# Attention weights times V: a full-fp32 product for some off-diagonal blocks, V kept resident in fp32; FFN up-projection re-tiled into five equal PSUM windows

A Trainium2 kernel in raw Bass, reviewed for correctness before it was run.

## The reference

~~~python
import jax, jax.numpy as jnp
from jax import lax
import numpy as np
D_MODEL = 1024
BATCH = 1
SEQ = 2048
DEPTH = 1
DEC_BATCH = 1
DEC_SEQ = 32
PAST_LEN = 1024
CHUNK = 64
D_MIX = D_MODEL
ML_HEADS = 4
ML_DIM = 128
ML_WIDTH = ML_HEADS * ML_DIM
SB_HEADS = 8
SB_DIM = 64
SB_WIDTH = SB_HEADS * SB_DIM
Q_BLOCK = 128
D_FF = 2816
CONV_W = 3
EPS = 1e-6
SPLIT_SIZES = (ML_WIDTH, ML_WIDTH, ML_WIDTH, ML_WIDTH, ML_HEADS, ML_HEADS, SB_WIDTH, SB_WIDTH, SB_WIDTH)
D_IN = 4 * ML_WIDTH + 2 * ML_HEADS + 3 * SB_WIDTH
kernel_name = "hymba_mlstm_stickbreaking_convffn_step"
def rmsnorm(x, w):
    xf = x.astype(jnp.float32)
    y = xf * lax.rsqrt(jnp.mean(xf * xf, axis=-1, keepdims=True) + EPS)
    return (y * w.astype(jnp.float32)).astype(x.dtype)
def adaln(c, w_ada, b_ada):
    mod = jax.nn.silu(c) @ w_ada + b_ada
    return jnp.split(mod[:, None, :], 6, axis=-1)
def split_proj(proj):
    idx, acc = [], 0
    for s in SPLIT_SIZES[:-1]:
        acc += s
        idx.append(acc)
    return jnp.split(proj, idx, axis=-1)
def mlstm_chunk(state, inp):
    C, n, m = state
    q, k, v, ig, lf = inp
    L = q.shape[2]
    b = jnp.cumsum(lf, axis=-1)
    causal = jnp.tril(jnp.ones((L, L), dtype=bool))
    d_log = jnp.where(causal, b[..., :, None] - b[..., None, :] + ig[..., None, :], -jnp.inf)
    inter = b + m[..., None]
    m_t = jnp.maximum(inter, jnp.max(d_log, axis=-1))
    w_intra = jnp.exp(d_log - m_t[..., None])
    w_inter = jnp.exp(inter - m_t)
    s = jnp.einsum('bhtd,bhsd->bhts', q, k) * w_intra
    num = w_inter[..., None] * jnp.einsum('bhtd,bhde->bhte', q, C) + jnp.einsum('bhts,bhse->bhte', s, v)
    den = w_inter * jnp.einsum('bhtd,bhd->bht', q, n) + jnp.sum(s, axis=-1)
    h = num / jnp.maximum(jnp.abs(den), jnp.exp(-m_t))[..., None]
    b_last = b[..., -1]
    w_k = b_last[..., None] - b + ig
    m_new = jnp.maximum(b_last + m, jnp.max(w_k, axis=-1))
    decay = jnp.exp(b_last + m - m_new)
    wk = jnp.exp(w_k - m_new[..., None])
    C_new = decay[..., None, None] * C + jnp.einsum('bhs,bhsd,bhse->bhde', wk, k, v)
    n_new = decay[..., None] * n + jnp.einsum('bhs,bhsd->bhd', wk, k)
    return (C_new, n_new, m_new), h
def mlstm_prompt(q, k, v, ig, lf):
    B, H, T, _ = q.shape
    nc = T // CHUNK
    def to_chunks(t):
        return jnp.moveaxis(t.reshape(t.shape[:2] + (nc, CHUNK) + t.shape[3:]), 2, 0)
    init = (jnp.zeros((B, H, ML_DIM, ML_DIM), jnp.float32),
            jnp.zeros((B, H, ML_DIM), jnp.float32),
            jnp.zeros((B, H), jnp.float32))
    state, h = lax.scan(mlstm_chunk, init, (to_chunks(q), to_chunks(k), to_chunks(v), to_chunks(ig), to_chunks(lf)))
    h = jnp.moveaxis(h, 0, 2).reshape(B, H, T, ML_DIM)
    return h, state
def stick_breaking_block(q, k, v, q_pos, k_pos):
    z = jnp.einsum('bhtd,bhsd->bhts', q, k).astype(jnp.float32) * (SB_DIM ** -0.5)
    mask = k_pos[None, :] < q_pos[:, None]
    log_beta = jnp.where(mask, jax.nn.log_sigmoid(z), -jnp.inf)
    log_1m = jnp.where(mask, jax.nn.log_sigmoid(-z), 0.0)
    rest = lax.cumsum(log_1m, axis=3, reverse=True) - log_1m
    a = jnp.exp(log_beta + rest)
    return jnp.einsum('bhts,bhsd->bhtd', a.astype(v.dtype), v)
def sb_prompt(q, k, v):
    B, H, T, d = q.shape
    nb = T // Q_BLOCK
    qb = jnp.moveaxis(q.reshape(B, H, nb, Q_BLOCK, d), 2, 0)
    k_pos = jnp.arange(T)
    def one_block(args):
        q_blk, start = args
        return stick_breaking_block(q_blk, k, v, start + jnp.arange(Q_BLOCK), k_pos)
    o = lax.map(one_block, (qb, jnp.arange(nb) * Q_BLOCK))
    return jnp.moveaxis(o, 0, 2).reshape(B, H, T, d)
def conv_ffn(h, conv_state, w_up, w_conv, b_conv, w_down):
    u = h @ w_up
    T = u.shape[1]
    padded = jnp.concatenate([conv_state.astype(u.dtype), u], axis=1)
    uc = sum(padded[:, j:j + T] * w_conv[j] for j in range(CONV_W)) + b_conv
    a, g = jnp.split(uc, 2, axis=-1)
    out = (jax.nn.silu(a) * g) @ w_down
    return out, padded[:, -(CONV_W - 1):]
def trunk_layer(x, c, p, ml_state=None, k_past=None, v_past=None, conv_state=None):
    B, T, _ = x.shape
    sh1, sc1, g1, sh2, sc2, g2 = adaln(c, p['w_ada'], p['b_ada'])
    h = rmsnorm(x, p['norm1_w']) * (1 + sc1) + sh1
    mq, mk, mv, mo, mi, mf, sq, sk, sv = split_proj(h @ p['w_in'])
    def heads(t, nh):
        return t.reshape(B, T, nh, -1).transpose(0, 2, 1, 3).astype(jnp.float32)
    q_a = heads(mq, ML_HEADS)
    k_a = heads(mk, ML_HEADS) * (ML_DIM ** -0.5)
    v_a = heads(mv, ML_HEADS)
    ig = (mi + p['b_ig']).astype(jnp.float32).transpose(0, 2, 1)
    lf = jax.nn.log_sigmoid((mf + p['b_fg']).astype(jnp.float32)).transpose(0, 2, 1)
    if ml_state is None:
        h_cell, ml_new = mlstm_prompt(q_a, k_a, v_a, ig, lf)
    else:
        st = tuple(s.astype(jnp.float32) for s in ml_state)
        ml_new, h_cell = mlstm_chunk(st, (q_a, k_a, v_a, ig, lf))
    h_cell = rmsnorm(h_cell.transpose(0, 2, 1, 3), p['ml_norm_w']).reshape(B, T, ML_WIDTH).astype(x.dtype)
    y_a = h_cell * jax.nn.sigmoid(mo)
    q_b = rmsnorm(sq.reshape(B, T, SB_HEADS, SB_DIM), p['sb_q_norm_w'])
    k_rows = rmsnorm(sk.reshape(B, T, SB_HEADS, SB_DIM), p['sb_k_norm_w'])
    v_rows = sv.reshape(B, T, SB_HEADS, SB_DIM)
    if k_past is None:
        o_b = sb_prompt(q_b.transpose(0, 2, 1, 3), k_rows.transpose(0, 2, 1, 3), v_rows.transpose(0, 2, 1, 3))
    else:
        P = k_past.shape[1]
        k_all = jnp.concatenate([k_past.astype(k_rows.dtype), k_rows], axis=1).transpose(0, 2, 1, 3)
        v_all = jnp.concatenate([v_past.astype(v_rows.dtype), v_rows], axis=1).transpose(0, 2, 1, 3)
        o_b = stick_breaking_block(q_b.transpose(0, 2, 1, 3), k_all, v_all, P + jnp.arange(T), jnp.arange(P + T))
    y_b = rmsnorm(o_b.transpose(0, 2, 1, 3).reshape(B, T, SB_WIDTH), p['sb_out_norm_w'])
    mix = jnp.concatenate([y_a, y_b], axis=-1) @ p['w_out']
    x = x + g1 * mix
    h2 = rmsnorm(x, p['norm2_w']) * (1 + sc2) + sh2
    if conv_state is None:
        conv_state = jnp.zeros((B, CONV_W - 1, 2 * D_FF), x.dtype)
    f_out, conv_new = conv_ffn(h2, conv_state, p['w_up'], p['w_conv'], p['b_conv'], p['w_down'])
    x = x + g2 * f_out
    return x, ml_new, k_rows, v_rows, conv_new
def setup_inputs(seed: int = 0) -> dict:
    key = jax.random.key(seed)
    ks = jax.random.split(key, 32)
    nrm = lambda k, shape: jax.random.normal(k, shape, jnp.float32)
    return {
        "x_prompt": nrm(ks[0], (BATCH, SEQ, D_MODEL)),
        "x_sample": nrm(ks[1], (DEC_BATCH, DEC_SEQ, D_MODEL)),
        "c_prompt": nrm(ks[2], (BATCH, D_MODEL)),
        "c_sample": nrm(ks[3], (DEC_BATCH, D_MODEL)),
        "state_mlstm_c": 0.1 * nrm(ks[4], (DEPTH, DEC_BATCH, ML_HEADS, ML_DIM, ML_DIM)),
        "state_mlstm_n": 0.5 * nrm(ks[5], (DEPTH, DEC_BATCH, ML_HEADS, ML_DIM)),
        "state_mlstm_m": 0.5 * nrm(ks[6], (DEPTH, DEC_BATCH, ML_HEADS)),
        "cache_sb_k": nrm(ks[7], (DEPTH, DEC_BATCH, PAST_LEN, SB_HEADS, SB_DIM)),
        "cache_sb_v": nrm(ks[8], (DEPTH, DEC_BATCH, PAST_LEN, SB_HEADS, SB_DIM)),
        "state_ffn_conv": nrm(ks[9], (DEPTH, DEC_BATCH, CONV_W - 1, 2 * D_FF)),
        "w_ada": 0.5 * D_MODEL ** -0.5 * nrm(ks[10], (DEPTH, D_MODEL, 6 * D_MODEL)),
        "b_ada": 0.01 * nrm(ks[11], (DEPTH, 6 * D_MODEL)),
        "norm1_w": 1.0 + 0.02 * nrm(ks[12], (DEPTH, D_MODEL)),
        "w_in": D_MODEL ** -0.5 * nrm(ks[13], (DEPTH, D_MODEL, D_IN)),
        "b_ig": 0.1 * nrm(ks[14], (DEPTH, ML_HEADS)),
        "b_fg": 3.0 + 0.5 * nrm(ks[15], (DEPTH, ML_HEADS)),
        "ml_norm_w": 1.0 + 0.02 * nrm(ks[16], (DEPTH, ML_HEADS, ML_DIM)),
        "sb_q_norm_w": 1.0 + 0.02 * nrm(ks[17], (DEPTH, SB_DIM)),
        "sb_k_norm_w": 1.0 + 0.02 * nrm(ks[18], (DEPTH, SB_DIM)),
        "sb_out_norm_w": 1.0 + 0.02 * nrm(ks[19], (DEPTH, SB_WIDTH)),
        "w_out": D_MIX ** -0.5 * nrm(ks[20], (DEPTH, D_MIX, D_MODEL)),
        "norm2_w": 1.0 + 0.02 * nrm(ks[21], (DEPTH, D_MODEL)),
        "w_up": D_MODEL ** -0.5 * nrm(ks[22], (DEPTH, D_MODEL, 2 * D_FF)),
        "w_conv": CONV_W ** -0.5 * nrm(ks[23], (DEPTH, CONV_W, 2 * D_FF)),
        "b_conv": 0.01 * nrm(ks[24], (DEPTH, 2 * D_FF)),
        "w_down": D_FF ** -0.5 * nrm(ks[25], (DEPTH, D_FF, D_MODEL)),
    }
def reference(x_prompt, x_sample, c_prompt, c_sample, state_mlstm_c, state_mlstm_n, state_mlstm_m,
              cache_sb_k, cache_sb_v, state_ffn_conv, w_ada, b_ada, norm1_w, w_in, b_ig, b_fg,
              ml_norm_w, sb_q_norm_w, sb_k_norm_w, sb_out_norm_w, w_out, norm2_w, w_up, w_conv,
              b_conv, w_down):
    weights = {"w_ada": w_ada, "b_ada": b_ada, "norm1_w": norm1_w, "w_in": w_in, "b_ig": b_ig,
               "b_fg": b_fg, "ml_norm_w": ml_norm_w, "sb_q_norm_w": sb_q_norm_w,
               "sb_k_norm_w": sb_k_norm_w, "sb_out_norm_w": sb_out_norm_w, "w_out": w_out,
               "norm2_w": norm2_w, "w_up": w_up, "w_conv": w_conv, "b_conv": b_conv, "w_down": w_down}
    y_p, y_s = x_prompt, x_sample
    pc, pn, pm, pk, pv, pf = [], [], [], [], [], []
    sc, sn, sm, sk, sv, sf = [], [], [], [], [], []
    for l in range(DEPTH):
        p = {name: w[l] for name, w in weights.items()}
        y_p, (c_new, n_new, m_new), k_new, v_new, f_new = trunk_layer(y_p, c_prompt, p)
        pc.append(c_new); pn.append(n_new); pm.append(m_new); pk.append(k_new); pv.append(v_new); pf.append(f_new)
        y_s, (c_new, n_new, m_new), k_new, v_new, f_new = trunk_layer(
            y_s, c_sample, p, (state_mlstm_c[l], state_mlstm_n[l], state_mlstm_m[l]),
            cache_sb_k[l], cache_sb_v[l], state_ffn_conv[l])
        sc.append(c_new); sn.append(n_new); sm.append(m_new); sk.append(k_new); sv.append(v_new); sf.append(f_new)
    return (y_p, y_s,
            jnp.stack(pc), jnp.stack(pn), jnp.stack(pm), jnp.stack(pk), jnp.stack(pv), jnp.stack(pf),
            jnp.stack(sc), jnp.stack(sn), jnp.stack(sm), jnp.stack(sk), jnp.stack(sv), jnp.stack(sf))
_drawn_inputs = setup_inputs
def setup_inputs(seed=0):
    import zlib
    import numpy as np
    out = dict(_drawn_inputs(seed))
    spreads = {}
    factors = {'cache_sb_k': 4.362,
     'b_fg': 2.693,
     'ml_norm_w': 8.0,
     'sb_q_norm_w': 8.0,
     'sb_k_norm_w': 2.823,
     'sb_out_norm_w': 8.0,
     'norm2_w': 2.784,
     'b_conv': 8.0}
    for name, (base, spread) in spreads.items():
        noise = np.random.default_rng([zlib.crc32(name.encode()), seed]).standard_normal(out[name].shape)
        drawn = base * np.exp(spread * noise) if base else spread * noise
        out[name] = __import__('jax').numpy.asarray(drawn.astype(out[name].dtype))
    for name, factor in factors.items():
        out[name] = (out[name] * factor).astype(out[name].dtype)
    return out
~~~

## The kernel before

This version passed the check below.

Parts that the change does not touch are left out, as marked.

~~~python
from contextlib import ExitStack
import numpy as np
import concourse.bass as bass
from concourse import mybir
F32 = mybir.dt.float32
F32R = mybir.dt.float32r
ACT = mybir.ActivationFunctionType
ALU = mybir.AluOpType
AX = mybir.AxisListType
P = 128
D = 1024
KD = D // P
SEQ, DEC, PAST = 2048, 32, 1024
NPT = SEQ // P
NT = NPT + 1
TOK = NT * P
MH, MD = 4, 128
SH, SD = 8, 64
W5 = 512
FF = 2816
NF = FF // P
EPS = 1e-6
FAR = -1e30
NPB = PAST // P
NMOD = 2 * KD
# ... lines 26 to 37 left out
class Kernel:
# ... lines 39 to 41 left out
    def sem(self, name):
        self.nsem += 1
        self.own.append(self.nc.alloc_semaphore(f"{name}_{self.nsem}"))
# ... lines 45 to 51 left out
    def scratch(self, name, shape, dt=F32):
        self.d[name] = self.nc.dram_tensor(name, shape, dt, kind="Internal").ap()
        return self.d[name]
def sbuf(nc, ctx, name, shape, dt=F32):
    return ctx.enter_context(nc.sbuf_tensor(name, shape, dt))
def psum(nc, ctx, name, shape):
    return ctx.enter_context(nc.psum_tensor(name, shape, F32))
def modulation(k, c):
# ... lines 60 to 63 left out
    NCH = NMOD // 4
# ... lines 65 to 163 left out
def normalise(k, c, src, scale, shift0, hH, hL, name="a"):
    nc, d = k.nc, k.d
    NX = 4
# ... lines 167 to 239 left out
def project(k, c, hH, hL, w_dram, group0, n_groups, out_dram, normed):
    nc, d = k.nc, k.d
    NB, NS, NR, NW = 5 if normed else 6, 4, 4, 11 if normed else 12
# ... lines 243 to 251 left out
    AHEAD = NW - KD
    with ExitStack() as s:
# ... lines 254 to 295 left out
        def _(act):
# ... lines 297 to 311 left out
            def std(g, t):
                act.wait_ge(reduced, g * NT + t + 1)
                nc.scalar.activation(nst[:, t % 2, 1], nst[:, t % 2, 0], ACT.Sqrt, bias=c["eps"][:],
                                     scale=1.0 / SD).then_inc(std_ready, 1)
            def take_turned(n):
                act.wait_ge(turned, n + 1)
                at_least(act, turn_stored[n % 2], 16 * (n // 2))
                nc.scalar.activation(xT[:, n % 2], pT[:], ACT.Copy).then_inc(turn_taken, 1)
            def group(g, last, first=False):
                for t in range(NT):
                    if normed and g * NT + t >= 2:
# ... lines 323 to 342 left out
        def _(pool):
            if normed:
                pool.dma_start(nw[:], d["sb_norms"]).then_inc(norm_in, 16)
            def store_turned(n):
                g, t = n // NT, n % NT
                pool.wait_ge(turn_taken, n + 1)
                dst = d["qk_T"][g, :, :, t * P:(t + 1) * P].rearrange("(j a) e t -> (a e) j t", a=2)
                pool.dma_start(dst, xT[:, n % 2]).then_inc(turn_stored[n % 2], 16)
            def split_low(g, kk):
                pool.wait_ge(w_high, g * KD + kk + 1)
# ... lines 353 to 375 left out
        if normed:
            @block.vector
            def _(dve):
                dve.wait_ge(norm_in, 16)
                nc.vector.tensor_scalar(nw[:, 0], nw[:, 0], SD ** -0.5, None, ALU.mult).then_inc(q_scaled, 1)
                dve.wait_ge(q_scaled, 1)
                with dve.Fori(0, n_groups) as g:
# ... lines 383 to 435 left out
def project_gates(k, c, hH, hL):
# ... lines 437 to 440 left out
    with ExitStack() as s:
# ... lines 442 to 454 left out
        def _(dve):
# ... lines 456 to 459 left out
            for n, (a, w) in enumerate(spans):
                dve.wait_ge(summed, n + 1)
                nc.vector.tensor_copy(out[:, a:a + w], acc[:, n, 0:w]).then_inc(taken, 1)
        @block.tensor
        def _(pe):
# ... lines 465 to 471 left out
LEADS = dict(A=-1, E=2, L=2, LO=0, SP=1, B=3, AL=-2, z=4, av=-3)
def attention(k, c):
    nc, d = k.nc, k.d
    NG = SEQ // W5
    steps = [(T, b) for T in reversed(range(NG)) for b in reversed(range(4 * T + 4))]
    N = len(steps)
    NZ, R = 5, 4
# ... lines 479 to 482 left out
        "exponent_ready", "a_ready", "a_high", "a_low", "av_done", "o_taken", "o_folded", "fold_taken", "softplus_raw",
        "z_bounded", "operands_high", "operands_ready")
    stored = [k.sem("o_stored0"), k.sem("o_stored1")]
    with ExitStack() as s:
        Q = sbuf(nc, s, "aq", [P, 2, SEQ], F32R)
        K = sbuf(nc, s, "ak", [P, SEQ], F32R)
        V = sbuf(nc, s, "av", [P, NPT, 2, SD], F32R)
        xq = sbuf(nc, s, "axq", [P, 2, W5])
        xk = sbuf(nc, s, "axk", [P, 2, W5])
        xv = sbuf(nc, s, "axv", [P, 2, 4, SD])
        ring = {n: sbuf(nc, s, f"a{n}", [P, R, W5], dt) for n, dt in (
            ("E", F32), ("L", F32), ("SP", F32), ("SH", F32R), ("SL", F32R), ("A", F32), ("AH", F32R), ("AL", F32R),
            ("CA", F32))}
        Osb = sbuf(nc, s, "aO", [P, 2, W5])
        of = sbuf(nc, s, "aof", [P, 2, 4, SD])
        Z = psum(nc, s, "a_z", [P, NZ, W5])
        O = psum(nc, s, "a_out", [P, 2, W5])
        F = psum(nc, s, "a_fold", [P, 4, SD])
        block = s.enter_context(nc.Block())
        last = {m: T for m, (T, b) in enumerate(steps) if b == 0}
        first = {m: T for m, (T, b) in enumerate(steps) if b == 4 * T + 3}
        def cols(m):
            T, b = steps[m]
            return slice(max(0, b - 4 * T) * P, W5)
        def own(m):
            T, b = steps[m]
            return slice((b - 4 * T) * P, (b - 4 * T + 1) * P) if b >= 4 * T else None
        def at(name, m, span=None):
            return ring[name][:, m % R, span or cols(m)]
        def freed(eng, sem, h, m, depth=R):
            at_least(eng, sem, h * N + m - depth + 1)
        def pipeline(eng, ops):
            def slots(h, span, back, ahead):
                for n in span:
                    for op, lead in ops:
                        m = n + lead
                        if 0 <= m < N:
                            op(h, m)
                        elif m < 0 and back:
                            op(h - 1, m + N)
                        elif m >= N and ahead:
# ... lines 524 to 534 left out
        @block.sync
        def _(sp):
            def load(h, n):
                G = NG - 1 - n
                at_least(sp, ops_ready, h * NG + n - 1)
                for x, which in ((xq, 0), (xk, 1)):
                    src = d["qk_T"][which, bass.ds(h, 1), :, G * W5:(G + 1) * W5].rearrange("o e t -> (o e) t")
                    for half in range(2):
                        sp.dma_start(x[half * SD:(half + 1) * SD, n % 2], src).then_inc(x_in[n % 2], 16)
                sp.dma_start(xv[:, n % 2], d["proj_out"][4, G * W5:(G + 1) * W5, bass.ds(h * SD, SD)]
                             .rearrange("(b p) e -> p b e", p=P)).then_inc(x_in[n % 2], 16)
            def store(h, n):
                G = NG - 1 - n
                sp.wait_ge(fold_taken, h * NG + n + 1)
                dst = d["o_d"][bass.ds(G * W5, W5), bass.ds(h * SD, SD)].rearrange("(j p) e -> p j e", p=P)
                sp.dma_start(dst, of[:, n % 2]).then_inc(stored[n % 2], 16)
            for n in range(NG):
                load(0, n)
            with sp.Fori(0, SH - 1) as h:
# ... lines 554 to 561 left out
        def _(act):
            def E(h, m):
                act.wait_ge(z_bound, h * N + m + 1)
                nc.scalar.activation(at("E", m), at("E", m), ACT.Exp).then_inc(e_ready, 1)
            def L(h, m):
                act.wait_ge(e_ready, h * N + m + 1)
                freed(act, raw_sp, h, m)
                nc.scalar.activation(at("L", m), at("E", m), ACT.Ln, bias=1.0).then_inc(l_ready, 1)
            def A(h, m):
                act.wait_ge(z_full, h * N + m + 1)
                freed(act, al_ready, h, m)
                nc.scalar.activation(at("A", m), Z[:, m % NZ, cols(m)], ACT.Exp).then_inc(a_ready, 1)
                freed(act, av_done, h, m)
                nc.scalar.activation(at("AH", m), Z[:, m % NZ, cols(m)], ACT.Exp).then_inc(ah_ready, 1)
            def split(h, n, m=None):
                G = NG - 1 - n
                span = slice(G * W5, (G + 1) * W5)
                act.wait_ge(x_in[n % 2], 80 * (h * (NG // 2) + n // 2 + 1))
                if m is not None:
                    act.wait_ge(av_done, (h - 1) * N + m + 1)
                cp = nc.scalar.activation
                cp(K[:, span], xk[:, n % 2], ACT.Copy)
                cp(Q[:, 0, span], xq[:, n % 2], ACT.Copy)
                cp(Q[:, 1, span], xq[:, n % 2], ACT.Copy)
                cp(V[:, 4 * G:4 * G + 4, 0, :], xv[:, n % 2], ACT.Copy).then_inc(ops_high, 1)
            act.preload_act_table_set("natural_log_exp_and_others")
            for n in range(NG):
                split(0, n)
            pipeline(act, [(A, LEADS["A"]), (E, LEADS["E"]), (L, LEADS["L"]), (next_group(split), -4)])
        @block.vector
        def _(dve):
            v = nc.vector
            def SP(h, m):
                dve.wait_ge(l_ready, h * N + m + 1)
                freed(dve, later_ready, h, m)
                freed(dve, low, h, m)
                v.tensor_tensor(at("SP", m), at("L", m), Z[:, m % NZ, cols(m)], ALU.max).then_inc(raw_sp, 1)
                if own(m):
                    dve.wait_ge(raw_sp, h * N + m + 1)
                    v.tensor_tensor(at("SP", m, own(m)), at("SP", m, own(m)), c["keep"][:], ALU.mult).then_inc(sp_ready, 1)
            def BOUND(h, m):
                dve.wait_ge(z_ready, h * N + m + 1)
                freed(dve, l_ready, h, m)
                v.tensor_scalar(at("E", m), Z[:, m % NZ, cols(m)], 41.0, None, ALU.min).then_inc(z_bound, 1)
            def LO(h, m):
                dve.wait_ge(high, h * N + m + 1)
                freed(dve, z_full, h, m)
                v.tensor_tensor(at("SL", m), at("SP", m), at("SH", m).bitcast(F32), ALU.subtract).then_inc(low, 1)
            def AL(h, m):
                dve.wait_ge(a_ready, h * N + m + 1)
                dve.wait_ge(ah_ready, h * N + m + 1)
                freed(dve, av_done, h, m)
                v.tensor_tensor(at("AL", m), at("A", m), at("AH", m).bitcast(F32), ALU.subtract).then_inc(al_ready, 1)
            def OUT(h, m):
                if m in last:
                    n = NG - 1 - last[m]
                    dve.wait_ge(av_done, h * N + m + 1)
                    at_least(dve, folded, h * NG + n - 1)
                    v.tensor_copy(Osb[:, n % 2], O[:, n % 2]).then_inc(o_taken, 1)
            def FOLDED(h, m):
# ... lines 622 to 626 left out
            def split(h, n, m=None):
                G = NG - 1 - n
                span = slice(G * W5, (G + 1) * W5)
                top, bottom = slice(0, SD), slice(SD, P)
                dve.wait_ge(ops_high, h * NG + n + 1)
                for dst, x, rows in ((K[:, span], xk[:, n % 2], bottom), (Q[:, 0, span], xq[:, n % 2], bottom),
                                     (Q[:, 1, span], xq[:, n % 2], top)):
                    v.tensor_tensor(dst[rows], x[rows], dst[rows].bitcast(F32), ALU.subtract)
                blocks = slice(4 * G, 4 * G + 4)
                v.tensor_tensor(V[:, blocks, 1, :], xv[:, n % 2], V[:, blocks, 0, :].bitcast(F32),
                                ALU.subtract).then_inc(ops_ready, 1)
            for n in range(NG):
                split(0, n)
            pipeline(dve, [(LO, LEADS["LO"]), (SP, LEADS["SP"]), (BOUND, LEADS["B"]), (AL, LEADS["AL"]), (OUT, -4),
                           (FOLDED, -6), (next_group(split), -5)])
        @block.gpsimd
        def _(pool):
            ones = lambda n: c["one"][:].to_broadcast([P, n])
            masked = [sum(own(x) is not None for x in range(m + 1)) for m in range(N)]
            tt = nc.gpsimd.tensor_tensor
            def HI(h, m):
                pool.wait_ge(raw_sp, h * N + m + 1)
                at_least(pool, sp_ready, h * masked[-1] + masked[m])
                freed(pool, z_full, h, m)
                tt(at("SH", m), at("SP", m), ones(W5 - cols(m).start), ALU.mult).then_inc(high, 1)
            def SUM(h, m):
                at_least(pool, later_ready, h * N + m)
# ... lines 654 to 659 left out
                op.then_inc(later_ready, 1)
            pipeline(pool, [(HI, 1), (SUM, 1)])
        @block.tensor
        def _(pe):
            go = dict(start=False, stop=True, skip_group_check=True)
            def z(h, m):
                T, b = steps[m]
                if T == NG - 1 and b % 4 == 3:
                    pe.wait_ge(ops_ready, h * NG + NG - b // 4)
                freed(pe, ah_ready, h, m, NZ)
                span = slice(4 * T * P + cols(m).start, 4 * T * P + W5)
                for part in range(2):
                    mm = nc.tensor.matmul(Z[:, m % NZ, cols(m)], K[:, b * P:(b + 1) * P], Q[:, part, span],
                                          start=(part == 0), stop=(part == 1))
                mm.then_inc(z_ready, 1)
            def sub(h, m):
                to = Z[:, m % NZ]
                pe.wait_ge(raw_sp, h * N + m + 1)
                if m not in first:
# ... lines 679 to 683 left out
                pe.wait_ge(high, h * N + m + 1)
                nc.tensor.matmul(to[:, cols(m)], c["tri_r"][:], at("SH", m), **go)
                pe.wait_ge(low, h * N + m + 1)
                nc.tensor.matmul(to[:, cols(m)], c["tri_r"][:], at("SL", m), **go).then_inc(z_full, 1)
            def av(h, m):
                T, b = steps[m]
                n = NG - 1 - T
                if m in first:
                    at_least(pe, o_taken, h * NG + n - 1)
                vb = V[:, b].rearrange("p n e -> p (n e)")
                pe.wait_ge(ah_ready, h * N + m + 1)
                nc.tensor.matmul(O[:, n % 2, cols(m)], vb, at("AH", m), start=(m in first), stop=False,
                                 skip_group_check=True)
                pe.wait_ge(al_ready, h * N + m + 1)
                nc.tensor.matmul(O[:, n % 2, cols(m)], vb, at("AL", m), start=False, stop=(m in last),
                                 skip_group_check=True).then_inc(av_done, 1)
            def fold(h, m):
                if m in last:
                    n = NG - 1 - last[m]
                    pe.wait_ge(o_taken, h * NG + n + 1)
                    at_least(pe, fold_taken, h * NG + n)
                    for j in range(4):
                        mm = nc.tensor.matmul(F[:, j, :], Osb[:, n % 2, j * P:(j + 1) * P], c["fold"][:],
# ... lines 707 to 709 left out
def attention_sample(k, c):
    nc, d = k.nc, k.d
    N, NZ, W = NPB + 1, 3, SH * DEC
# ... lines 713 to 719 left out
    with ExitStack() as s:
        q = sbuf(nc, s, "bq", [P, 2, SH, P], F32R)
        K = sbuf(nc, s, "bK", [P, N, SH, P], F32R)
        V = sbuf(nc, s, "bV", [P, N, SH, 2, SD], F32R)
# ... lines 724 to 732 left out
        Z = psum(nc, s, "b_z", [P, NZ, W5])
        O = psum(nc, s, "b_out", [P, W5])
        F = psum(nc, s, "b_fold", [DEC, W5])
# ... lines 736 to 741 left out
        def _(sp):
            own = tok(NPT)
            sp.dma_start(xq[:].rearrange("p h e -> p (h e)"), d["proj_out"][5, own, :]).then_inc(q_in, 16)
            for x, g, cache, sem in ((xk, 6, "past_k", k_in), (xv, 4, "past_v", v_in)):
                sp.dma_start(x[:, 0], d["proj_out"][g, own, :]).then_inc(sem, 16)
                sp.dma_start(x[:, 1:], d[cache].rearrange("(b p) n -> p b n", p=P)).then_inc(sem, 16)
            sp.wait_ge(fold_taken, 1)
            sp.dma_start(d["o_d"][SEQ:, :], out[:]).then_inc(stored, 16)
            sp.wait_ge(stored, 16)
        def blk(m):
# ... lines 752 to 756 left out
        def _(act):
# ... lines 758 to 769 left out
            for i in range(N + 1):
                if i < N:
                    parts_high(i + 1)
                for n in turns_of(i):
                    act.wait_ge(qk_turned, n + 1)
                    nc.scalar.activation(turns[n][3], pT[:, n % 2], ACT.Copy).then_inc(qk_taken, 1)
            act.preload_act_table_set("natural_log_exp_and_others")
            for m in range(N + 1):
                if m < N:
                    act.wait_ge(z_bound, m + 1)
                    at = ring["E"][:, m % 2]
                    nc.scalar.activation(at, at, ACT.Exp).then_inc(e_ready, 1)
                    act.wait_ge(e_ready, m + 1)
                    if m >= 2:
# ... lines 784 to 786 left out
                if n >= 0:
                    act.wait_ge(z_full, n + 1)
                    if n >= 2:
                        act.wait_ge(al_ready, n - 1)
                        act.wait_ge(av_done, n - 1)
                    nc.scalar.activation(ring["A"][:, n % 2], Z[:, n % NZ, 0:W], ACT.Exp).then_inc(a_ready, 1)
                    nc.scalar.activation(ring["AH"][:, n % 2], Z[:, n % NZ, 0:W], ACT.Exp).then_inc(ah_ready, 1)
        @block.vector
        def _(dve):
            v = nc.vector
            def bound(m):
                dve.wait_ge(z_ready, m + 1)
                if m >= 2:
                    dve.wait_ge(l_ready, m - 1)
                v.tensor_scalar(ring["E"][:, m % 2], Z[:, m % NZ, 0:W], 41.0, None, ALU.min).then_inc(z_bound, 1)
            for i in range(N + 1):
                src = xq[:] if i == 0 else xk[:, i - 1].rearrange("p (h e) -> p h e", e=SD)
# ... lines 804 to 810 left out
            for m in range(N):
# ... lines 812 to 815 left out
                if m >= 2:
                    dve.wait_ge(later_ready, m - 1)
                    dve.wait_ge(low, m - 1)
                    dve.wait_ge(high, m - 1)
                v.tensor_tensor(at, ring["L"][:, m % 2], Z[:, m % NZ, 0:W], ALU.max).then_inc(sp_raw, 1)
                if m == 0:
                    dve.wait_ge(sp_raw, 1)
# ... lines 823 to 826 left out
                v.tensor_tensor(ring["SL"][:, m % 2], at, ring["SH"][:, m % 2].bitcast(F32), ALU.subtract).then_inc(low, 1)
                dve.wait_ge(ah_ready, m + 1)
                dve.wait_ge(a_ready, m + 1)
                if m >= 2:
                    dve.wait_ge(av_done, m - 1)
                v.tensor_tensor(ring["AL"][:, m % 2], ring["A"][:, m % 2], ring["AH"][:, m % 2].bitcast(F32),
                                ALU.subtract).then_inc(al_ready, 1)
            dve.wait_ge(av_done, N)
            v.tensor_copy(Osb[:], O[:, 0:W]).then_inc(o_taken, 1)
            dve.wait_ge(folded, 1)
            dve.wait_ge(zeroed, 2)
            v.tensor_copy(out[0:DEC, :], F[:]).then_inc(fold_taken, 1)
        @block.gpsimd
        def _(pool):
            g = nc.gpsimd
            pool.wait_ge(v_in, 32)
            g.tensor_copy(V[:, :, :, 0], xv[:].rearrange("p b (h e) -> p b h e", e=SD)).then_inc(v_high, 1)
            g.memset(ring["CA"][:], 0.0).then_inc(zeroed, 1)
            g.memset(out[:], 0.0).then_inc(zeroed, 1)
# ... lines 846 to 858 left out
        def _(pe):
            mm = nc.tensor.matmul
            go = dict(start=False, stop=True, skip_group_check=True)
            def z(m):
                if m >= NZ:
                    pe.wait_ge(ah_ready, m - NZ + 1)
                for h in range(SH):
                    for part in range(2):
# ... lines 867 to 912 left out
def gate_rows(k, c, gc, dec):
# ... lines 914 to 919 left out
    with ExitStack() as s:
# ... lines 921 to 927 left out
        W = sbuf(nc, s, "rW", [96, NT, P])
# ... lines 929 to 1020 left out
def mlstm(k, c, gc, dec):
    nc, d = k.nc, k.d
    MA = MD + 1
# ... lines 1024 to 1036 left out
    NM = 6 * KD - NMOD
    with ExitStack() as s:
# ... lines 1039 to 1043 left out
        LG = sbuf(nc, s, "mLG", [2, 2, MH, P])
        RU = sbuf(nc, s, "mRU", [2, 2, MH, P])
        ks = sbuf(nc, s, "mks", [P, 2, MH, MD])
        qw = sbuf(nc, s, "mqw", [P, 2, MH, MD])
        VI = sbuf(nc, s, "mVI", [P, 2, MH, MA])
        VU = sbuf(nc, s, "mVU", [P, 2, MH, MA])
        T = sbuf(nc, s, "mT", [P, 2, 3, MH, P])
        DM = sbuf(nc, s, "mDM", [P, MH, P])
        WX = sbuf(nc, s, "mWX", [P, MH, P])
        SW = sbuf(nc, s, "mSW", [P, 2, MH, P])
        C = [sbuf(nc, s, "mC0", [P, MH, MA]), sbuf(nc, s, "mC1", [P, MH, MA])]
        dn = sbuf(nc, s, "mdn", [P, 4, MH])
        H = sbuf(nc, s, "mH", [P, 2, MH, MD])
# ... lines 1057 to 1282 left out
def output_projection(k, c):
# ... lines 1284 to 1287 left out
    NR = 4
# ... lines 1289 to 1294 left out
    with ExitStack() as s:
# ... lines 1296 to 1311 left out
        sample = lambda i: int(isinstance(i.t, int) and i.t == NPT)
        def weights_split(eng, kk):
            eng.wait_ge(w_high, kk + 1)
            (nc.gpsimd if kk % 2 == 0 else nc.vector).tensor_tensor(
                wL[:, kk], raw[:, kk % NR], wH[:, kk].bitcast(F32), ALU.subtract).then_inc(w_low[kk % 2], 1)
        @block.sync
        def _(sp):
            for n in range(2):
                src = d["mods"][n:n + 1, (2 * KD - NMOD) * P:(3 * KD - NMOD) * P]
                sp.dma_start(gate[:, n], src.to_broadcast([P, D])).then_inc(rows_in, 16)
            sp.dma_start(wrow[:], d["y_norms"]).then_inc(rows_in, 16)
            def load(i):
# ... lines 1324 to 1326 left out
                if isinstance(i.t, int) and i.t == 1:
                    sp.dma_start(o[:], d["proj_out"][3].rearrange("(n p) e -> p n e", p=P)).then_inc(o_in, 16)
            def residual(i):
                at_least(sp, x1_ready, i.t - 1)
# ... lines 1331 to 1349 left out
        def _(act):
# ... lines 1351 to 1356 left out
            for kk in range(KD):
                if 0 < kk and kk + NR - 1 < KD:
                    load(kk + NR - 1)
                act.wait_ge(raw_in[kk % NR], 16 * (kk // NR) + 16)
                nc.scalar.activation(wH[:, kk], raw[:, kk % NR], ACT.Copy).then_inc(w_high, 1)
            act.wait_ge(o_in, 16)
            nc.scalar.activation(o[:], o[:], ACT.Sigmoid).then_inc(sig_ready, 1)
# ... lines 1364 to 1374 left out
            def high(i):
                act.wait_ge(turned, i.t + 1)
                at_least(act, mix_ready, i.t - 1)
                nc.scalar.activation(yH[:, i.u], pT[:, i.u].rearrange("p (j e) -> p j e", e=P), ACT.Copy).then_inc(y_high, 1)
            def slot(i):
                if i.within(2):
# ... lines 1381 to 1389 left out
        def _(dve):
# ... lines 1391 to 1395 left out
            def norm(i):
# ... lines 1397 to 1407 left out
                yg = y_[:, 0:W5].unsqueeze(1)
                v.tensor_tensor(yg, yg, o[:, bass.ds(t, 1)], ALU.mult).then_inc(y_ready, 1)
            def low(i):
                dve.wait_ge(y_high, i.t + 1)
# ... lines 1412 to 1414 left out
            def finish(i):
# ... lines 1416 to 1418 left out
                dve.wait_ge(res_in[i.u], count + 16)
                v.tensor_tensor(mix[:, i.u], acc[:, i.u], gate[:, sample(i)], ALU.mult).then_inc(gated, 1)
                dve.wait_ge(gated, i.t + 1)
                v.tensor_tensor(mix[:, i.u], mix[:, i.u], x[:, i.u], ALU.add).then_inc(x1_ready, 1)
# ... lines 1423 to 1451 left out
                                                  start=(kk == 0 and n == 0), stop=(kk == KD - 1 and n == 2))
                mm.then_inc(mix_ready, 1)
                if i.within(2):
                    turn(i.ahead(2))
            turn(Turn(0, 0, 0))
            turn(Turn(1, 1, 0))
            turns_of_four(pe, slot)
def ffn_up(k, c, hH, hL):
    nc, d = k.nc, k.d
    NW = SEQ // W5
    NV = NW + 1
    NU = 2 + SEQ + 2 + DEC
    S0 = 2 + SEQ + 2
    parts = ((0, 0, SEQ), (SEQ, S0 - 2, DEC))
    raw_in = [k.sem("w_raw_loaded0"), k.sem("w_raw_loaded1")]
    (w_high, w_low, up_done, up_taken, consts_in, zeroed, first_tap, second_tap, conv_done, silu_ready, act_ready, kept,
     turned, ends_taken, ends_stored, history_set, stored) = k.sems(
        "w_high", "w_low", "up_done", "up_taken", "constants_loaded", "zeroed", "first_tap", "second_tap", "conv_done",
        "silu_ready", "act_ready", "last_rows_kept", "last_rows_turned", "last_rows_taken", "last_rows_stored",
        "history_set", "act_stored")
    with ExitStack() as s:
        raw = sbuf(nc, s, "fraw", [P, 2, KD, P])
        wH = sbuf(nc, s, "fwH", [P, 2, KD, P], F32R)
        wL = sbuf(nc, s, "fwL", [P, 2, KD, P], F32R)
        U = sbuf(nc, s, "fU", [P, 2, NU])
        V = sbuf(nc, s, "fV", [P, 2, SEQ + DEC])
        cw = sbuf(nc, s, "fcw", [P, 2 * NF, 3])
        cb = sbuf(nc, s, "fcb", [P, 2 * NF])
        cs = sbuf(nc, s, "fcs", [P, 2 * NF, 2])
        ends = sbuf(nc, s, "fends", [P, 2, 2, 2 * NF])
        ends_t = sbuf(nc, s, "fends_t", [4 * NF, 2, P])
        acc = psum(nc, s, "facc", [P, 2, NW, W5])
        block = s.enter_context(nc.Block())
        def pairs(eng, body):
            body(0, True)
            with eng.Fori(1, NF) as i:
                body(i, False)
        @block.sync
        def _(sp):
            for t, n in ((cw, "w_conv_T"), (cb, "b_conv_T"), (cs, "conv_state_T")):
                sp.dma_start(t[:], d[n]).then_inc(consts_in, 16)
            def load(i, first):
                for j in range(2):
                    if not first:
                        sp.wait_ge(w_low, 2 * i + j - 1)
                    sp.dma_start(raw[:, j], d["w_up"].rearrange("(q p) n -> p q n", p=P)
                                 [:, :, bass.ds(j * FF + i * P, P)]).then_inc(raw_in[j], 16)
            def store(i):
                sp.wait_ge(act_ready, i + 1)
                sp.dma_start(d["act_d"][0:NPT, :, bass.ds(i, 1), :].rearrange("t p o e -> p t (o e)"),
                             V[:, 0, 0:SEQ].rearrange("p (t e) -> p t e", e=P)).then_inc(stored, 16)
                sp.dma_start(d["act_d"][NPT, :, bass.ds(i, 1), 0:DEC].rearrange("p o e -> p (o e)"),
                             V[:, 0, SEQ:]).then_inc(stored, 16)
            load(0, True)
            with sp.Fori(1, NF) as i:
                load(i, False)
                store(i - 1)
            store(NF - 1)
            sp.wait_ge(ends_taken, 1)
            for t in range(2):
                sp.dma_start(d["conv_out"][t], ends_t[:, t]).then_inc(ends_stored, 16)
            sp.wait_ge(ends_stored, 32)
            sp.wait_ge(stored, 32 * NF)
        @block.scalar
        def _(act):
            def split(i, j, free=False):
                act.wait_ge(raw_in[j], 16 * i + 16)
                if not free:
                    act.wait_ge(up_done, NV * (2 * i + j - 1))
                nc.scalar.activation(wH[:, j], raw[:, j], ACT.Copy).then_inc(w_high, 1)
            def take(i, j, first=False):
                n = 2 * i + j
                if not first:
                    act.wait_ge(conv_done, n - 1)
                    act.wait_ge(kept, n - 1)
                for w in range(NV):
                    act.wait_ge(up_done, NV * n + w + 1)
                    src, dst = ((acc[:, j, w], U[:, j, 2 + w * W5:2 + (w + 1) * W5]) if w < NW else
                                (acc[:, j, 0, 0:DEC], U[:, j, S0:]))
                    nc.scalar.activation(dst, src, ACT.Copy).then_inc(up_taken, 1)
            def silu(i):
                act.wait_ge(conv_done, 2 * i + 1)
                nc.scalar.activation(V[:, 0], V[:, 0], ACT.Silu).then_inc(silu_ready, 1)
            split(0, 0, free=True)
            split(0, 1, free=True)
            take(0, 0, first=True)
            split(1, 0)
            take(0, 1, first=True)
            silu(0)
# ... lines 1541 to 1551 left out
        def _(pool):
            def body(i, first):
                for j in range(2):
                    pool.wait_ge(w_high, 2 * i + j + 1)
                    if not first:
                        pool.wait_ge(up_done, NV * (2 * i + j - 1))
                    nc.gpsimd.tensor_tensor(wL[:, j], raw[:, j], wH[:, j].bitcast(F32), ALU.subtract).then_inc(w_low, 1)
            pairs(pool, body)
        @block.vector
        def _(dve):
# ... lines 1562 to 1564 left out
            def conv(i, j, first):
# ... lines 1566 to 1568 left out
                if not first:
                    dve.wait_ge(conv_done, n - 1)
                v.tensor_copy(U[:, j:j + 1, S0 - 2:S0], cs[:, ft, :]).then_inc(history_set, 1)
                dve.wait_ge(up_taken, NV * (n + 1))
                dve.wait_ge(history_set, n + 1)
                if not first:
# ... lines 1575 to 1593 left out
                if first:
                    dve.wait_ge(zeroed, 1)
                conv(i, 0, first)
                conv(i, 1, first)
                dve.wait_ge(silu_ready, i + 1)
                dve.wait_ge(conv_done, 2 * i + 2)
                v.tensor_tensor(V[:, 0], V[:, 0], V[:, 1], ALU.mult).then_inc(act_ready, 1)
            pairs(dve, body)
            dve.wait_ge(turned, 1)
            v.tensor_copy(ends_t[:], acc[0:4 * NF, 0, 0, 0:2 * P].rearrange("p (m e) -> p m e", e=P)).then_inc(ends_taken, 1)
        @block.tensor
        def _(pe):
            def body(i, first):
                for j in range(2):
                    n = 2 * i + j
                    pe.wait_ge(w_high, n + 1)
                    pe.wait_ge(w_low, n + 1)
                    if not first:
                        pe.wait_ge(up_taken, NV * (n - 1))
                    for w in range(NV):
                        if w < NW:
                            dst, cols = acc[:, j, w], slice(w * W5, (w + 1) * W5)
                        else:
                            pe.wait_ge(up_taken, NV * n + 1)
                            dst, cols = acc[:, j, 0, 0:DEC], slice(SEQ, SEQ + DEC)
                        for kk in range(KD):
                            for m, (a, h) in enumerate(((wH, hH), (wH, hL), (wL, hH))):
                                mm = nc.tensor.matmul(dst, a[:, j, kk], h[:, kk, cols],
                                                      start=(kk == 0 and m == 0), stop=(kk == KD - 1 and m == 2))
                        mm.then_inc(up_done, 1)
            pairs(pe, body)
            pe.wait_ge(kept, 2 * NF)
            pe.wait_ge(up_taken, NV * 2 * NF)
            for m in range(2):
                mm = nc.tensor.transpose(acc[0:4 * NF, 0, 0, m * P:(m + 1) * P],
                                         ends[:, m].rearrange("p r n -> p (r n)"), c["ident"][:])
            mm.then_inc(turned, 1)
def ffn_down(k, c):
    nc, d = k.nc, k.d
    NR = 8
    raw_in = [k.sem(f"w_raw_loaded{n}") for n in range(NR)]
    act_in = [k.sem("act_loaded0"), k.sem("act_loaded1")]
    x_in = [k.sem("x1_loaded0"), k.sem("x1_loaded1")]
    stored = [k.sem("y_stored0"), k.sem("y_stored1")]
# ... lines 1638 to 1640 left out
    with ExitStack() as s:
# ... lines 1642 to 1652 left out
        class Tile:
            def __init__(self, half, t, u, r):
# ... lines 1655 to 1659 left out
                self.first = isinstance(t, int) and self.n < 2
        def half_tiles(eng, half, body, start=0):
            for t in range(start, 2):
                body(Tile(half, t, t, 0))
# ... lines 1664 to 1666 left out
            for t in range(NPT - 2, NT):
                body(Tile(half, t, t % 2, t // 2))
        def weights_split(eng, half, kk):
            q = half * NF + kk
            eng.wait_ge(w_high, q + 1)
            (nc.gpsimd if kk % 2 == 0 else nc.vector).tensor_tensor(
                wL[:, kk], raw[:, q % NR], wH[:, kk].bitcast(F32), ALU.subtract).then_inc(w_low[kk % 2], 1)
        @block.sync
        def _(sp):
# ... lines 1676 to 1681 left out
            def load(i):
# ... lines 1683 to 1687 left out
                if not i.first:
                    sp.wait_ge(y_ready, i.n - 1)
                sp.dma_start(x[:, i.b], d["x1_d"][tok(i.t), i.cols]).then_inc(x_in[i.b], 16)
            for kk in range(2):
                weights(0, kk)
# ... lines 1693 to 1695 left out
            for n in range(2):
                src = d["mods"][n:n + 1, (5 * KD - NMOD) * P:(6 * KD - NMOD) * P]
                sp.dma_start(gate[:, n], src.to_broadcast([P, D])).then_inc(gate_in, 16)
            half_tiles(sp, 0, load, start=1)
            for kk in range(NR):
# ... lines 1701 to 1706 left out
        def _(pool):
            def store(i):
                pool.wait_ge(y_ready, i.n + 1)
                pool.dma_start(d["y_out"][tok(i.t), i.cols], y[:, i.b]).then_inc(stored[i.b], 16)
            for kk in range(0, NF, 2):
                weights_split(pool, 0, kk)
# ... lines 1713 to 1724 left out
        def _(act):
            def split(half):
                for kk in range(NF):
# ... lines 1728 to 1731 left out
                    elif half:
                        act.wait_ge(down_done, NT)
                    nc.scalar.activation(wH[:, kk], raw[:, q % NR], ACT.Copy).then_inc(w_high, 1)
            def high(i):
                act.wait_ge(act_in[i.b], 16 * i.r + 16)
                if not i.first:
                    act.wait_ge(down_done, i.n - 1)
                nc.scalar.activation(aH[:, i.b, :, 0:i.width], a[:, i.b, :, 0:i.width], ACT.Copy).then_inc(a_high, 1)
            for half in range(2):
                high(Tile(half, 0, 0, 0))
# ... lines 1742 to 1744 left out
        def _(dve):
# ... lines 1746 to 1752 left out
            def finish(i):
                w, b = i.width, i.b
                dve.wait_ge(down_done, i.n + 1)
                at_least(dve, stored[b], 16 * i.r)
                v.tensor_tensor(y[0:w, b], acc[0:w, b], gate[0:w, int(i.sample), i.cols], ALU.mult).then_inc(gated, 1)
                dve.wait_ge(gated, i.n + 1)
                dve.wait_ge(x_in[b], 16 * i.r + 16)
# ... lines 1760 to 1781 left out
        def _(pe):
            def body(i):
# ... lines 1784 to 1788 left out
                for kk in range(NF):
# ... lines 1790 to 1794 left out
                    if i.sample and i.half == 0:
                        mm.then_inc(w_used if kk < NF - 1 else down_done, 1)
                if not (i.sample and i.half == 0):
                    mm.then_inc(down_done, 1)
# ... lines 1799 to 1854 left out
OUTS = {
# ... lines 1856 to 1907 left out
def kernel(**inputs):
# ... lines 1909 to 1912 left out
    dram = {n: nc.dram_tensor(n, a.shape, mybir.dt.from_np(a.dtype), kind="ExternalInput").ap() for n, a in arrays.items()}
    for n, shape in OUTS.items():
        dram[n] = nc.dram_tensor(n, shape, F32, kind="ExternalOutput").ap()
# ... lines 1916 to 1919 left out
~~~

## The change

In the prompt attention, about a third of the key blocks stop using the high/low float32r split of the weights. Those blocks need one exponential and one plain fp32 matmul of `VF` against `A`, so ScalarE and VectorE do less work. The raw V therefore stays resident for a whole head in `VF`, and the split semaphores count split blocks only.

In `ffn_up`, the 2080 token columns are cut into five equal windows of 416 instead of four of 512 plus one of 32. Five PSUM banks replace eight, and each bank is handed back to the tensor engine as soon as it is copied out.

~~~diff
--- before.py
+++ after.py
@@ -488,9 +488,9 @@
         K = sbuf(nc, s, "ak", [P, SEQ], F32R)
         V = sbuf(nc, s, "av", [P, NPT, 2, SD], F32R)
         xq = sbuf(nc, s, "axq", [P, 2, W5])
         xk = sbuf(nc, s, "axk", [P, 2, W5])
-        xv = sbuf(nc, s, "axv", [P, 2, 4, SD])
+        VF = sbuf(nc, s, "avf", [P, NPT, SD])
         ring = {n: sbuf(nc, s, f"a{n}", [P, R, W5], dt) for n, dt in (
             ("E", F32), ("L", F32), ("SP", F32), ("SH", F32R), ("SL", F32R), ("A", F32), ("AH", F32R), ("AL", F32R),
             ("CA", F32))}
         Osb = sbuf(nc, s, "aO", [P, 2, W5])
@@ -510,8 +510,22 @@
         def at(name, m, span=None):
             return ring[name][:, m % R, span or cols(m)]
         def freed(eng, sem, h, m, depth=R):
             at_least(eng, sem, h * N + m - depth + 1)
+        def splits(m):
+            return own(m) is not None or m % 2 == 0
+        n_splits = [sum(splits(x) for x in range(m + 1)) for m in range(N)]
+        def nth_split(h, m):
+            return h * n_splits[-1] + n_splits[m]
+        def before(h, m, depth):
+            if m >= depth:
+                return h, m - depth
+            return None if isinstance(h, int) and h == 0 else (h - 1, m - depth + N)
+        def wait_exps(eng, h, m):
+            if splits(m):
+                at_least(eng, ah_ready, nth_split(h, m))
+            else:
+                at_least(eng, a_ready, h * N + m + 1)
         def pipeline(eng, ops):
             def slots(h, span, back, ahead):
                 for n in span:
                     for op, lead in ops:
@@ -540,9 +554,11 @@
                 for x, which in ((xq, 0), (xk, 1)):
                     src = d["qk_T"][which, bass.ds(h, 1), :, G * W5:(G + 1) * W5].rearrange("o e t -> (o e) t")
                     for half in range(2):
                         sp.dma_start(x[half * SD:(half + 1) * SD, n % 2], src).then_inc(x_in[n % 2], 16)
-                sp.dma_start(xv[:, n % 2], d["proj_out"][4, G * W5:(G + 1) * W5, bass.ds(h * SD, SD)]
+                if not isinstance(h, int):
+                    sp.wait_ge(av_done, (h - 1) * N + max(m for m in last if last[m] == G) + 1)
+                sp.dma_start(VF[:, 4 * G:4 * G + 4], d["proj_out"][4, G * W5:(G + 1) * W5, bass.ds(h * SD, SD)]
                              .rearrange("(b p) e -> p b e", p=P)).then_inc(x_in[n % 2], 16)
             def store(h, n):
                 G = NG - 1 - n
                 sp.wait_ge(fold_taken, h * NG + n + 1)
@@ -568,12 +584,15 @@
                 freed(act, raw_sp, h, m)
                 nc.scalar.activation(at("L", m), at("E", m), ACT.Ln, bias=1.0).then_inc(l_ready, 1)
             def A(h, m):
                 act.wait_ge(z_full, h * N + m + 1)
-                freed(act, al_ready, h, m)
+                old = before(h, m, R)
+                if old and splits(old[1]):
+                    act.wait_ge(al_ready, nth_split(*old))
+                freed(act, av_done, h, m)
                 nc.scalar.activation(at("A", m), Z[:, m % NZ, cols(m)], ACT.Exp).then_inc(a_ready, 1)
-                freed(act, av_done, h, m)
-                nc.scalar.activation(at("AH", m), Z[:, m % NZ, cols(m)], ACT.Exp).then_inc(ah_ready, 1)
+                if splits(m):
+                    nc.scalar.activation(at("AH", m), Z[:, m % NZ, cols(m)], ACT.Exp).then_inc(ah_ready, 1)
             def split(h, n, m=None):
                 G = NG - 1 - n
                 span = slice(G * W5, (G + 1) * W5)
                 act.wait_ge(x_in[n % 2], 80 * (h * (NG // 2) + n // 2 + 1))
@@ -582,9 +601,9 @@
                 cp = nc.scalar.activation
                 cp(K[:, span], xk[:, n % 2], ACT.Copy)
                 cp(Q[:, 0, span], xq[:, n % 2], ACT.Copy)
                 cp(Q[:, 1, span], xq[:, n % 2], ACT.Copy)
-                cp(V[:, 4 * G:4 * G + 4, 0, :], xv[:, n % 2], ACT.Copy).then_inc(ops_high, 1)
+                cp(V[:, 4 * G:4 * G + 4, 0, :], VF[:, 4 * G:4 * G + 4], ACT.Copy).then_inc(ops_high, 1)
             act.preload_act_table_set("natural_log_exp_and_others")
             for n in range(NG):
                 split(0, n)
             pipeline(act, [(A, LEADS["A"]), (E, LEADS["E"]), (L, LEADS["L"]), (next_group(split), -4)])
@@ -607,10 +626,12 @@
                 dve.wait_ge(high, h * N + m + 1)
                 freed(dve, z_full, h, m)
                 v.tensor_tensor(at("SL", m), at("SP", m), at("SH", m).bitcast(F32), ALU.subtract).then_inc(low, 1)
             def AL(h, m):
+                if not splits(m):
+                    return
                 dve.wait_ge(a_ready, h * N + m + 1)
-                dve.wait_ge(ah_ready, h * N + m + 1)
+                dve.wait_ge(ah_ready, nth_split(h, m))
                 freed(dve, av_done, h, m)
                 v.tensor_tensor(at("AL", m), at("A", m), at("AH", m).bitcast(F32), ALU.subtract).then_inc(al_ready, 1)
             def OUT(h, m):
                 if m in last:
@@ -632,9 +653,9 @@
                 for dst, x, rows in ((K[:, span], xk[:, n % 2], bottom), (Q[:, 0, span], xq[:, n % 2], bottom),
                                      (Q[:, 1, span], xq[:, n % 2], top)):
                     v.tensor_tensor(dst[rows], x[rows], dst[rows].bitcast(F32), ALU.subtract)
                 blocks = slice(4 * G, 4 * G + 4)
-                v.tensor_tensor(V[:, blocks, 1, :], xv[:, n % 2], V[:, blocks, 0, :].bitcast(F32),
+                v.tensor_tensor(V[:, blocks, 1, :], VF[:, blocks], V[:, blocks, 0, :].bitcast(F32),
                                 ALU.subtract).then_inc(ops_ready, 1)
             for n in range(NG):
                 split(0, n)
             pipeline(dve, [(LO, LEADS["LO"]), (SP, LEADS["SP"]), (BOUND, LEADS["B"]), (AL, LEADS["AL"]), (OUT, -4),
@@ -665,9 +686,11 @@
             def z(h, m):
                 T, b = steps[m]
                 if T == NG - 1 and b % 4 == 3:
                     pe.wait_ge(ops_ready, h * NG + NG - b // 4)
-                freed(pe, ah_ready, h, m, NZ)
+                old = before(h, m, NZ)
+                if old:
+                    wait_exps(pe, *old)
                 span = slice(4 * T * P + cols(m).start, 4 * T * P + W5)
                 for part in range(2):
                     mm = nc.tensor.matmul(Z[:, m % NZ, cols(m)], K[:, b * P:(b + 1) * P], Q[:, part, span],
                                           start=(part == 0), stop=(part == 1))
@@ -689,13 +712,17 @@
                 T, b = steps[m]
                 n = NG - 1 - T
                 if m in first:
                     at_least(pe, o_taken, h * NG + n - 1)
+                wait_exps(pe, h, m)
+                if not splits(m):
+                    nc.tensor.matmul(O[0:SD, n % 2, cols(m)], VF[:, b], at("A", m), start=False, stop=(m in last),
+                                     skip_group_check=True).then_inc(av_done, 1)
+                    return
                 vb = V[:, b].rearrange("p n e -> p (n e)")
-                pe.wait_ge(ah_ready, h * N + m + 1)
                 nc.tensor.matmul(O[:, n % 2, cols(m)], vb, at("AH", m), start=(m in first), stop=False,
                                  skip_group_check=True)
-                pe.wait_ge(al_ready, h * N + m + 1)
+                pe.wait_ge(al_ready, nth_split(h, m))
                 nc.tensor.matmul(O[:, n % 2, cols(m)], vb, at("AL", m), start=False, stop=(m in last),
                                  skip_group_check=True).then_inc(av_done, 1)
             def fold(h, m):
                 if m in last:
@@ -1457,10 +1484,10 @@
             turn(Turn(1, 1, 0))
             turns_of_four(pe, slot)
 def ffn_up(k, c, hH, hL):
     nc, d = k.nc, k.d
-    NW = SEQ // W5
-    NV = NW + 1
+    NV = 5
+    WT = (SEQ + DEC) // NV
     NU = 2 + SEQ + 2 + DEC
     S0 = 2 + SEQ + 2
     parts = ((0, 0, SEQ), (SEQ, S0 - 2, DEC))
     raw_in = [k.sem("w_raw_loaded0"), k.sem("w_raw_loaded1")]
@@ -1479,9 +1506,9 @@
         cb = sbuf(nc, s, "fcb", [P, 2 * NF])
         cs = sbuf(nc, s, "fcs", [P, 2 * NF, 2])
         ends = sbuf(nc, s, "fends", [P, 2, 2, 2 * NF])
         ends_t = sbuf(nc, s, "fends_t", [4 * NF, 2, P])
-        acc = psum(nc, s, "facc", [P, 2, NW, W5])
+        acc = psum(nc, s, "facc", [P, NV, W5])
         block = s.enter_context(nc.Block())
         def pairs(eng, body):
             body(0, True)
             with eng.Fori(1, NF) as i:
@@ -1525,11 +1552,13 @@
                     act.wait_ge(conv_done, n - 1)
                     act.wait_ge(kept, n - 1)
                 for w in range(NV):
                     act.wait_ge(up_done, NV * n + w + 1)
-                    src, dst = ((acc[:, j, w], U[:, j, 2 + w * W5:2 + (w + 1) * W5]) if w < NW else
-                                (acc[:, j, 0, 0:DEC], U[:, j, S0:]))
-                    nc.scalar.activation(dst, src, ACT.Copy).then_inc(up_taken, 1)
+                    at, end = w * WT, min((w + 1) * WT, SEQ)
+                    op = nc.scalar.activation(U[:, j, 2 + at:2 + end], acc[:, w, 0:end - at], ACT.Copy)
+                    if end == SEQ:
+                        op = nc.scalar.activation(U[:, j, S0:], acc[:, w, SEQ - at:WT], ACT.Copy)
+                    op.then_inc(up_taken, 1)
             def silu(i):
                 act.wait_ge(conv_done, 2 * i + 1)
                 nc.scalar.activation(V[:, 0], V[:, 0], ACT.Silu).then_inc(silu_ready, 1)
             split(0, 0, free=True)
@@ -1599,24 +1628,19 @@
                 dve.wait_ge(conv_done, 2 * i + 2)
                 v.tensor_tensor(V[:, 0], V[:, 0], V[:, 1], ALU.mult).then_inc(act_ready, 1)
             pairs(dve, body)
             dve.wait_ge(turned, 1)
-            v.tensor_copy(ends_t[:], acc[0:4 * NF, 0, 0, 0:2 * P].rearrange("p (m e) -> p m e", e=P)).then_inc(ends_taken, 1)
+            v.tensor_copy(ends_t[:], acc[0:4 * NF, 0, 0:2 * P].rearrange("p (m e) -> p m e", e=P)).then_inc(ends_taken, 1)
         @block.tensor
         def _(pe):
             def body(i, first):
                 for j in range(2):
                     n = 2 * i + j
                     pe.wait_ge(w_high, n + 1)
                     pe.wait_ge(w_low, n + 1)
-                    if not first:
-                        pe.wait_ge(up_taken, NV * (n - 1))
                     for w in range(NV):
-                        if w < NW:
-                            dst, cols = acc[:, j, w], slice(w * W5, (w + 1) * W5)
-                        else:
-                            pe.wait_ge(up_taken, NV * n + 1)
-                            dst, cols = acc[:, j, 0, 0:DEC], slice(SEQ, SEQ + DEC)
+                        at_least(pe, up_taken, NV * (n - 1) + w + 1 if not first or j else 0)
+                        dst, cols = acc[:, w, 0:WT], slice(w * WT, (w + 1) * WT)
                         for kk in range(KD):
                             for m, (a, h) in enumerate(((wH, hH), (wH, hL), (wL, hH))):
                                 mm = nc.tensor.matmul(dst, a[:, j, kk], h[:, kk, cols],
                                                       start=(kk == 0 and m == 0), stop=(kk == KD - 1 and m == 2))
@@ -1624,9 +1648,9 @@
             pairs(pe, body)
             pe.wait_ge(kept, 2 * NF)
             pe.wait_ge(up_taken, NV * 2 * NF)
             for m in range(2):
-                mm = nc.tensor.transpose(acc[0:4 * NF, 0, 0, m * P:(m + 1) * P],
+                mm = nc.tensor.transpose(acc[0:4 * NF, 0, m * P:(m + 1) * P],
                                          ends[:, m].rearrange("p r n -> p (r n)"), c["ident"][:])
             mm.then_inc(turned, 1)
 def ffn_down(k, c):
     nc, d = k.nc, k.d
~~~

## The check

The check is the build for the chip, then a run in the instruction-level simulator with its race detector on. The run must end, and the outputs must be finite and agree with the reference within bounds. The ways it can end:

A. it passes
B. a data race: two accesses to the same memory (SBUF, PSUM or DRAM) that nothing orders, a PSUM bank conflict among them
C. a semaphore race: a wait that different increments can meet, or an increment or clear that is not ordered with a wait and can change what the wait sees
D. deadlock or hang: instructions wait on each other for ever, whether the build finds the cycle, the simulator stops, or the run times out
E. NaN or inf turns up in an output or on the way
F. wrong values: finite, but they differ from the reference by more than the check allows
G. a read of memory that was never written or still holds another tile's data, or an access out of bounds
H. the build refuses the kernel: no space, an operand or instruction that the hardware rules do not allow, or a check of the builder such as low-precision accumulation
I. the chip stops the program with an error

## The review, before the run

**Split counts.** `steps` holds 16+12+8+4 = 40 blocks. `splits(m)` is true for the 16 diagonal blocks and the even others, which gives 28 per head.
- `ah_ready` and `al_ready` are incremented only on those blocks. Every visible wait on them now goes through `nth_split`.
- `a_ready` still counts all 40, and `wait_exps` uses it for the unsplit blocks.
- N = 40 is a multiple of R = 4 and NZ = 5, so ring slots stay aligned across heads.
- `before` returns None only for the integer head 0. Otherwise it gives `(h - 1, m - depth + N)`. For example, `z(h, 0)` waits for block 35, which is unsplit, through `a_ready`.

**A and AH rings.** `A` now has two readers, VectorE's `AL` and the PE. `freed(act, av_done, h, m)` stands before both writes, and `av_done` follows `al_ready` on split blocks. Safe.

**Z reuse.** On an unsplit block the last reader is the `A` exponential. The VectorE reads come earlier, through `raw_sp` and `z_full`. Safe.

**O accumulation.** The first four blocks of each group are diagonal, hence split. Their columns grow from 384:512 to 0:512 on all 128 partitions.
- Every written-bit is therefore set before an unsplit matmul adds into `O[0:SD]` with `start=False`.
- Rows 64–127 keep the low-V part and `fold` adds the halves, so A·V in the upper half is right.
- Groups T = 3, 2, 1 end on unsplit blocks 15, 27, 35, so `stop` covers only 64 partitions. `skip_group_check=True` is set, and the Trainium skill's PSUM page says the last-matmul flag has no observable effect.

**VF reuse.** The load for the next head writes blocks 4G..4G+3. The last group that reads them is T = G, because groups run 3 to 0.
- `sp.wait_ge(av_done, (h - 1) * N + max(...) + 1)` waits for exactly that group's last block.
- Earlier ScalarE and VectorE reads are ordered by `ops_ready`.
- The new data reaches the PE through `x_in`, `ops_high`, `ops_ready` and the wait in `z`. Each load still makes five DMAs, matching 80.

**Deadlock over the later load.** This place deserves the least trust, because the body of the SP loop is not shown.
- ScalarE's `split(h+1, n, m)` at slot m+4 now waits for a DMA that waits for `av(m)` at PE slot m+3.
- `av(m)` needs `A` at ScalarE slot m+1 and, on a split block, `AL` at VectorE slot m+2, both earlier, and ScalarE already waited for the same `av_done`.
- If the loop alternates load and store, `store(h, 2)` needs `FOLDED` at VectorE slot 41, before `load(h+1, 3)` needs `av(39)` at PE slot 42. No cycle.
- Issuing all four loads before any store could close a cycle.

**SBUF.** `VF` is 4 KiB per partition against 2 KiB for `xv`. Attention's own tensors come to about 122 KiB.

**FFN windows.** 5 × 416 = 2080 and 416 ≤ 512, so each matmul stays in one bank.
- Window 4 covers 1664..2080. It copies 384 columns to `U[1666:2050]` and 32 columns to `U[2052:2084]`. The history columns 2050 and 2051 stay untouched.
- The first of the two copies carries no increment. The second is on the same in-order engine, as with the existing `cp` chain.
- NV was already 5, so waits on `up_done` and `up_taken` elsewhere keep their meaning.

**FFN bank reuse.** PE window (n, w) waits `up_taken >= 5(n-1)+w+1`, which is the copy of the same bank for n-1. Only n = 0 skips the wait.
- ScalarE's visible order is `take(0,0)`, `split(1,0)`, `take(0,1)`. The split for n waits only for the matmuls of n-2, so nothing before `take(n-1)` needs the matmuls of n. No cycle.
- The final transposes into bank 0 wait for all copies. The three-index `acc` slices match the new shape.

**Numerics.** The fp32 product replaces a split approximation and should be no worse. Both operands are F32.

Chances: A 0.86, B 0.03, C 0.01, D 0.05, E 0.01, F 0.01, G 0.01, H 0.02, I 0.00.

Forecast: A

## The result

The version passed the check.

## Why

The run settles the outcome: build, simulated run, race detector and comparison all passed. What follows is why the riskiest places hold. The slips named here are not run.

**Semaphores that count only split blocks.** The steps have 16 + 12 + 8 + 4 = 40 blocks per head. `own(m) is not None or m % 2 == 0` leaves out 12 of them: m = 5, 7, 9, 11, 13, 15, 21, 23, 25, 27, 33, 35. So `ah_ready` and `al_ready` rise by 28 per head, and every printed wait on them uses `nth_split`. A wait left at `h * N + m + 1` would ask for 40 at the end of head 0, which gives only 28 increments. ScalarE cannot supply 12 more from the next head, because `A` waits on `av_done` four blocks back, so it would hang. `z` needs the last reader of a Z bank. For an unsplit block that is the `A` exponential, so `wait_exps` falls back to `a_ready`, which still counts all 40.

**The A ring gained a reader.** The tensor engine now reads `A` directly on unsplit blocks. Block 9 reuses the slot of block 5, which has no `AL`, so the `al_ready` wait is skipped. `freed(act, av_done, h, m)` is the wait that names the old matmul before the new write. `z_full` may order the two as well, through the tensor engine's own order, but the lead of `sub` is left out above. The change moved that line above the write of `A`. In its old place, between the writes of `A` and `AH`, it would have left the write of `A` with no wait of its own on that matmul.

**Half-height accumulation.** Each group opens with four diagonal blocks, whose columns widen from 384:512 to 0:512. All four are split, so they write all 128 rows of O. Unsplit blocks then add into `O[0:SD]` with `start=False`, on columns the group has already written. Without the `own(m)` term, block 39 would be unsplit. It is the first in its group to write columns 0:128, so rows 64–127 there would keep older data, and `v.tensor_copy(Osb[:, n % 2], O[:, n % 2])` would carry that into the fold.

**VF is overwritten for the next head.** Groups run T = 3, 2, 1, 0, and group T reads blocks 0 to 4T+3. The last group that uses blocks 4G to 4G+3 is therefore group G. There they are diagonal and their matmuls read `V`, so matmuls read VF itself in group G+1 at the latest, and a wait for group G covers that. The new wait on `av_done` asks for 16, 28, 36 and 40 blocks of the previous head, which are the ends of those groups. ScalarE and VectorE also read VF when they split V, and the matmuls come after that through `ops_ready`.

**Progress of that load.** In code order, block m's `AL` is at slot m+2, its `av` at m+3, and ScalarE's split for the next head at m+4. The split waits for a load that waits for work in earlier slots. The SP loop body is left out above, so the code printed does not prove this alone. The run ending does.

**FFN windows.** 5 × 416 = 2080, and 416 fp32 columns fit one bank. The last window starts at 1664 and is cut at 2048: 384 columns to `U[1666:2050]` and 32 to `U[2052:2084]`, leaving the two history columns alone. Bank w is written again only after `NV * (n - 1) + w + 1` copies, which includes the copy of that bank for n-1. Without the `w + 1`, the matmul could write a bank before its copy. The printed ScalarE order `take(0, 0)`, `split(1, 0)`, `take(0, 1)` never waits for matmuls that wait for a later copy.

**Not settled.** A pass shows the error is within the check's bounds. It does not show whether the fp32 product is closer to the reference than the split, nor whether either change is faster.

## On a chip

The Trainium skill's PSUM page gives one written-bit per 32-partition quadrant and fp32 column, cleared by a start over the whole bank in the quadrants it writes. `O[0:SD]` covers two whole quadrants and each group opens with a start over all four, so that page gives no reason for the accumulation to differ on a chip. Nothing shown says how the chip's fp32 matmul compares in precision or time with the split it replaces. The last FFN window also relies on two ScalarE copies finishing in order, since only the second carries the increment; no chip run is shown.

## The review in hindsight

The review forecast A, and the version passed. Two steps decided it. The first was counting 28 split blocks per head and checking each `ah_ready` and `al_ready` wait against `nth_split`. The second was seeing that the four diagonal blocks write all 128 rows of every column before any matmul into `O[0:SD]`.

It put its largest remaining doubt on a deadlock through the later `VF` load, because the SP loop body is left out, and gave D 0.05. Its slot argument fits the printed waits, and the run's ending closes the matter.

Two statements are loose. The account of `before` leaves out the case of m at or above the depth, where it stays in the same head: `before(0, 9, R)` gives `(0, 5)`. "The last group that reads them is T = G" is true of V, but group G's matmuls on those blocks are split and do not read VF, so the wait is later than VF needs. Nothing in the forecast hangs on either.

## What to carry to other kernels

When a step becomes conditional, recount its semaphore and rewrite every wait on it in the new count; then find, for each buffer, which reader is last on the path that skips the step. When some accumulating matmuls cover only part of a PSUM tile, check that full-height matmuls of the same group have written every row and column that will be read out. When a double-buffered operand becomes resident, the next load must wait for the last consumer of that slice, and that wait must be traced for a cycle.
